# A change to a kernel

A Trainium2 kernel in raw Bass. Each change is traced through the code before it is run; then its result is given, and at the end why.

## The inputs

From the reference program:

~~~python
D_MODEL = 1024
BATCH = 1
SEQ = 256
DEPTH = 2
CONV_DIM = 512
CONV_WIDTH = 3
NSA_HEADS = 8
NSA_GROUPS = 2
HEADS_PER_GROUP = NSA_HEADS // NSA_GROUPS
HEAD_DIM = 64
ROT_DIM = HEAD_DIM // 4
ROPE_THETA = 500000.0
CMP_BLOCK = 32
CMP_STRIDE = 16
CMP_HIDDEN = 256
SLC_BLOCK = 64
N_SELECT = 16
WINDOW = 512
MEM_LEN = 256
MEM_HEADS = 4
MEM_HEAD_DIM = 128
D_FF = 2816
Q_BLOCK = 128
EPS = 1e-6
NEG = -1e30
BIG = 1e30
SPLIT_SIZES = (CONV_DIM, CONV_DIM, CONV_DIM, NSA_HEADS * HEAD_DIM, 6 * NSA_GROUPS * HEAD_DIM, 3 * NSA_HEADS, MEM_HEADS * MEM_HEAD_DIM, 3 * D_MODEL)
MIX_IN = 3 * CONV_DIM + NSA_HEADS * HEAD_DIM + 6 * NSA_GROUPS * HEAD_DIM + 3 * NSA_HEADS + MEM_HEADS * MEM_HEAD_DIM + 3 * D_MODEL
RMS_EPS = 1e-6
SSD_HEAD_DIM = 64
SSD_D_INNER = D_MODEL
SSD_HEADS = SSD_D_INNER // SSD_HEAD_DIM
SSD_GROUPS = 4
SSD_D_STATE = 128
SSD_CONV = 4
SSD_CHUNK = 256
SSD_CONV_DIM = SSD_D_INNER + 2 * SSD_GROUPS * SSD_D_STATE
DIL_HEAD_DIM = 64
DIL_HEADS_PER_GROUP = 8
def setup_inputs(seed=0):
    out = dict(first_inputs(seed))
    for name, value in second_inputs(seed + 1).items():
        if name != "x":
            out[name + "_2"] = value
    return out
def setup_inputs(seed=0):
    import zlib
    import numpy as np
    out = dict(_drawn_inputs(seed))
    spreads = {}
    factors = {'mem_norm': 6.194,
     'cmp_pos_k': 8.0,
     'cmp_k_b1': 31.362,
     'cmp_v_b1': 8.0,
     'even_conv_b_2': 8.0,
     'even_ssd_norm_w_2': 2.826,
     'even_q_norm_2': 8.0,
     'even_k_norm_2': 8.0,
     'odd_norm_w_2': 8.0,
     'odd_q_norm_2': 8.0,
     'odd_k_norm_2': 8.0}
    for name, (base, spread) in spreads.items():
        noise = np.random.default_rng([zlib.crc32(name.encode()), seed]).standard_normal(out[name].shape)
        drawn = base * np.exp(spread * noise) if base else spread * noise
        out[name] = jnp.asarray(drawn.astype(out[name].dtype))
    for name, factor in factors.items():
        out[name] = (out[name] * factor).astype(out[name].dtype)
    return out
~~~

## The kernel

This version passes the check below. Parts that the changes do not touch are left out, as marked.

~~~python
from contextlib import ExitStack
import concourse.bass as bass
import numpy as np
from concourse import mybir
F32 = mybir.dt.float32
F32R = mybir.dt.float32r
I32 = mybir.dt.int32
ALU = mybir.AluOpType
ACT = mybir.ActivationFunctionType
AX = mybir.AxisListType
P = 128
SEQ, NT = 256, 2
D, KD = 1024, 8
DEPTH = 2
FF = 2816
FT = FF // P
# ... lines 17 to 28 left out
CHUNK, SLOTS = 3072, 4
# ... lines 30 to 57 left out
UNIT, HIGHS = CHUNK // 3, 6
# ... lines 59 to 66 left out
EARLY_GATES = 4
# ... lines 68 to 75 left out
LAYER_SPLIT = [*range(U_FFN1, U_FFN1 + N_FFN), *AB_UNITS, *CMP_UNITS, *GATE_UNITS, *BRANCH_UNITS, *OUT_UNITS,
# ... lines 77 to 103 left out
    for kind, first, n in (("gate", U_GATE, N_GATE), ("branch", U_BRANCH, N_BRANCH)):
# ... lines 105 to 128 left out
def occupants(units, used, before):
# ... lines 130 to 132 left out
    for u in units:
# ... lines 134 to 136 left out
        free_at.append(max(last[place(u)] + 1, 1 - HIGHS))
# ... lines 138 to 141 left out
BANKS = {"G": 2, "T": 2, "Y": 4}
FIRST_BANK = {"G": 0, "T": 2, "Y": 4}
# ... lines 144 to 149 left out
MIX_UNITS = [("mem", h, 0) for h in range(4)] + [("nsa", a, branch) for a in range(4) for branch in range(2)]
# ... lines 151 to 159 left out
def gates_at(s):
    first = EARLY_GATES + 2 * min(s, 8) + max(min(s, len(MIX_UNITS)) - 8, 0)
    return range(first, first + (2 if s < 8 else 1 if s < len(MIX_UNITS) else 0))
class Jobs:
    def __init__(self):
        self.turn = dict.fromkeys(BANKS, 0)
        self.count = [0] * 8
        self.number = {}
    def add(self, ring, *name):
        at = FIRST_BANK[ring] + self.turn[ring] % BANKS[ring]
        self.turn[ring] += 1
        self.put(at, *name)
    def put(self, bank, *name):
        self.number[name] = (bank, self.count[bank])
        self.count[bank] += 1
    def norm(self, name):
        for i in range(NT):
            for half in range(2):
                self.add("T", "norm", name, i, half)
# ... lines 179 to 181 left out
    def attention(self, tag, units):
        lag, outputs = LAG[tag], 0
        for s in range(len(units) + lag + 1):
# ... lines 185 to 187 left out
            if tag == "mix":
                for n in gates_at(s):
                    self.put(6 + n % 2, "gate", *divmod(n, 3))
            if 0 <= s - lag < len(units):
                for b in range(BRANCHES[units[s - lag][0]]):
                    self.add("T", "PT", tag, s - lag, b)
            if s > lag and units[s - lag - 1][2] == 0:
                if tag == "mix":
                    self.put(4 + outputs % 2, "PV", tag, s - lag - 1)
                else:
                    self.add("Y", "PV", tag, s - lag - 1)
                outputs += 1
    def ffn(self, f):
# ... lines 201 to 206 stand in the diff
def layer_jobs():
    j = Jobs()
    for h in range(3):
        j.add("G", "mk", h)
    j.ffn(0)
    j.add("G", "mk", 3)
    j.norm("mix")
    for i in range(NT):
# ... lines 215 to 217 left out
    for kind, at in ROPED:
        j.add("T", "rot", kind, at)
# ... lines 220 to 225 left out
    for name in (("hidT", 0), ("hidT", 1), ("cmp_kv",), ("cmp_S", 0), ("cmp_S", 1), ("cmp_PT",)):
        j.add("T", *name)
# ... lines 228 to 235 left out
def tail_jobs():
# ... lines 237 to 244 left out
    for i in range(NT):
        j.add("T", "dt", i)
    for n in range(4):
        j.add("T", "xs", n)
    for n in range(12):
        j.add("T", "qkT", "dil", n)
    for g in range(4):
        j.add("G", "cb", g)
    for name in ("acs", "acsT"):
        j.add("T", name)
    j.four("scan")
    for t in range(4):
        j.put(2 + t % 2, "eg", t)
    for i in range(NT):
        j.put(2 + i, "eb", 8, i)
# ... lines 260 to 262 left out
    for n in range(4):
        j.add("T", "yT", n)
# ... lines 265 to 269 left out
    for n in range(8):
        j.add("T", "qkT", "moba", n)
# ... lines 272 to 279 left out
FRONT = Jobs()
FRONT.norm("mem")
LAYER, TAIL = layer_jobs(), tail_jobs()
# ... lines 283 to 302 left out
def build(nc, weights, par, par2, const, posts, x_in, mem_in, pos_in, out):
    ctx = ExitStack()
    with ctx:
        def sb(name, shape, dt=F32):
            return ctx.enter_context(nc.sbuf_tensor(name, shape, dt))
        def sem(name):
            return ctx.enter_context(nc.semaphore(name))
# ... lines 310 to 314 left out
        full = [sem(f"full{b}") for b in range(8)]
        free = [sem(f"free{b}") for b in range(8)]
        lay = [0]
        class Job:
            def __init__(self, *name, plus=0):
                part = FRONT if name in FRONT.number else LAYER if name in LAYER.number else TAIL
                self.at, n = part.number[name]
                self.bank = psum[:, self.at, :]
                layers_done = DEPTH if part is TAIL else lay[0]
                before = 0 if part is FRONT else layers_done * LAYER.count[self.at] + FRONT.count[self.at]
                self.round = before + n + plus
                self.full, self.free = full[self.at], free[self.at]
            def wait_empty(self, eng):
                eng.wait_ge(self.free, self.round + 1)
            def wait_full(self, eng):
                eng.wait_ge(self.full, self.round + 1)
            def wait_emptied(self, eng):
                eng.wait_ge(self.free, self.round + 2)
# ... lines 333 to 335 left out
        class Split:
            def __init__(self, u, it=0):
                tail = u >= U_EVEN
                table, room = (TAIL_SPLIT, TAIL_ROOM) if tail else (LAYER_SPLIT, LAYER_ROOM)
                if not tail and u >= 3 * LAYER_CHUNKS:
                    n = table.index(u - 3 * LAYER_CHUNKS)
                    free_at = len(LAYER_SPLIT) + room[n]
                    n += len(LAYER_SPLIT)
                else:
                    n = table.index(u)
                    free_at = room[n]
                before, rounds = ((DEPTH * len(LAYER_SPLIT), 0) if tail else
                                  (lay[0] * len(LAYER_SPLIT), lay[0] * (LAYER_CHUNKS // SLOTS)))
                before = before + it * (3 * SLOTS)
                self.slot, part = u // 3 % SLOTS, slice(u % 3 * UNIT, (u % 3 + 1) * UNIT)
                self.arrived = 16 * (rounds + it + (u // 3 // SLOTS + 1))
                self.room = before + (free_at + HIGHS)
                self.count = before + (n + 1)
                self.raw, self.low = ring[:, self.slot, part], ring_r[:, self.slot, part]
                kind, at = place(u)
                self.high = {"ring": highs, "cmp": cmp_highs, "gate": gate_highs, "branch": branch_highs, "out": out_highs,
                             "even_out": even_highs, "odd_out": odd_highs, "held": held_highs}[kind][at]
                if kind == "held":
                    self.low = held_lows[at]
# ... lines 360 to 363 left out
        def high_part(eng, u, it=0):
            unit = Split(u, it)
            eng.wait_ge(w_full[unit.slot], unit.arrived)
            eng.wait_ge(h_room, unit.room)
            eng.activation(unit.high, unit.raw, ACT.Copy).then_inc(h_ready, 1)
        def low_part(eng, u, it=0):
# ... lines 370 to 375 stand in the diff
            eng.tensor_tensor(hL[:, i, ks, :], h_whole[:, i, ks, :], hH[:, i, ks, :].bitcast(F32), ALU.subtract)\
                .then_inc(nL_ready[i], 1)
        def two_names(name, shape):
            with nc.sbuf_tensor(name, shape, F32) as plain:
                pass
            return plain, sb(name + "_r", shape, F32R)
        ring, ring_r = two_names("ring", [P, SLOTS, CHUNK])
# ... lines 383 to 385 left out
        cst = sb("cst", [P, n_const])
        pars = sb("pars", [P, DEPTH * n_par])
        pl = sb("pl", [P, n_par])
        p2 = sb("p2", [P, n_par2])
        def C(name):
            return cst[:, cst_at[name][0]:cst_at[name][1]]
        def A(name):
            return pl[:, par_at[name][0]:par_at[name][1]]
        def A2(name):
# ... lines 395 to 402 stand in the diff
        ss, std, rstd = small[:, 2:4], small[:, 4:6], small[:, 6:8]
        pss, pstd, prstd = small[:, 8:10], small[:, 10:12], small[:, 12:14]
        mx3 = small[:, 16:28].rearrange("p (u n) -> p u n", u=2)
        nmx = small[:, 28:36].rearrange("p (u n) -> p u n", u=2)
        sm = small[:, 36:44].rearrange("p (u n) -> p u n", u=2)
        rs = small[:, 44:52].rearrange("p (u n) -> p u n", u=2)
        act, act_r = two_names("act", [P, 2, 2, SEQ])
        sil, gT = act[:, 0], act[:, 1]
        Sb = sb("Sb", [P, 2, 3 * 384])
        PTs, PTs_r = two_names("PTs", [P, 2, 3 * 384])
        Sflat = Sb[:, :, :].rearrange("p u n -> p (u n)")
        PTflat = PTs[:, :, :].rearrange("p u n -> p (u n)")
        junk = Sflat[:, 0:D]
        REGION = 22700
        region, region_r = two_names("region", [P, REGION])
# ... lines 418 to 452 left out
        s2 = Space(PTflat, 2304)
# ... lines 454 to 461 left out
        xtok = r2.take(NT, D)
# ... lines 463 to 473 left out
        ebuf = PTflat[:, 0:4 * 384].rearrange("p (u h t) -> p u h t", u=2, h=2)
        square, turning = PTflat[:, 0:DIL_H * HD], PTflat[:, DIL_H * HD:DIL_H * HD + 4 * DIL_H * ROT]
        ysb = xbcT[:, 0:8, :].rearrange("p (i f) t -> p i (f t)", i=NT)
        yt = xbcT[:, 8:16, :].rearrange("p (i f) t -> p i (f t)", i=NT)
        xdt = ysb
        ogT = xbcT[:, 0:8, :]
        odd_qkT = region[:, 17408:17408 + 16 * SEQ].rearrange("p (t s) -> p t s", t=16)
        H_ring = region_r[:, 0:HIGHS * UNIT]
# ... lines 482 to 487 stand in the diff
        gate_highs = [region_r[:, at_h:at_h + UNIT], region_r[:, at_h + UNIT:at_h + 2 * UNIT],
                      act_r[:, :, :, :].rearrange("p a b t -> p (a b t)"),
                      region_r[:, at_q:at_q + UNIT]]
        cmp_highs = [gpost_r[:, 0, :]]
        flat_parts = region_r[:, at_y + CF * SEQ:at_y + CF * SEQ + 2 * 16 * 4 * NCMP]\
# ... lines 493 to 506 left out
        even_highs = [region_r[:, at_xtok:at_xtok + UNIT], region_r[:, at_xtok + UNIT:at_xtok + 2 * UNIT],
                      hH_buffer[:, 0:UNIT], hH_buffer[:, UNIT:2 * UNIT], None, None, None,
# ... lines 509 to 516 left out
        branch_highs = [buffer[:, half * UNIT:(half + 1) * UNIT]
                        for buffer in (hH_buffer, xs_r[:, :, :].rearrange("p i n -> p (i n)")) for half in range(2)]
# ... lines 519 to 521 left out
        def gated_parts(f, t):
            if f and t >= FT - 3:
                return g_late[:, t - (FT - 3), 0], g_late[:, t - (FT - 3), 1]
            return gH[:, t % 2], gL[:, t % 2]
        w_full = [sem(f"w_full{s}") for s in range(SLOTS)]
        w_used = [sem(f"w_used{s}") for s in range(SLOTS)]
        h_ready, l_ready = sem("h_ready"), sem("l_ready")
# ... lines 529 to 535 stand in the diff
        gp_full = [sem(f"gp_full{s}") for s in range(2)]
        ident_in, const_in, par_in, par2_in = (sem(n) for n in ("ident_in", "const_in", "par_in", "par2_in"))
        x_here, mem_here, pos_here = sem("x_here"), sem("mem_here"), sem("pos_here")
        x_ready = sem("x_ready")
        std_ready = sem("std_ready")
        root_ready = sem("root_ready")
        xs_ready = sem("xs_ready")
        post_std = sem("post_std")
        sil_ready = sem("sil_ready")
# ... lines 545 to 561 left out
        class Own:
            def __init__(self, eng, counted, per_layer):
                self.eng, self.sem, self.per_layer = eng, counted, per_layer
                self.n = self.before = 0
# ... lines 566 to 568 left out
            def settle(self):
                self.eng.wait_ge(self.sem, self.before + lay[0] * self.per_layer + self.n)
            def layers_begin(self):
                self.before, self.n = self.n, 0
            def layer_ends(self):
                assert self.n == self.per_layer, (self.sem, self.n)
        def layers(eng, body, counter=None):
            if counter is not None:
                counter.layers_begin()
            for index in range(DEPTH):
# ... lines 579 to 581 left out
                body()
# ... lines 583 to 587 left out
        def repeat(eng, n, body):
            with eng.Fori(0, n) as index:
                body(index)
# ... lines 591 to 624 left out
        def _(sp):
            lay[0] = 0
            first = P + 1
            sp.dma_start(rope_out[:, 0, :].bitcast(I32), pos_in[0].partition_broadcast(P)).then_inc(pos_here, 16)
            sp.dma_start(cst[:, 0:first], const[:, 0:first]).then_inc(ident_in, 16)
            sp.dma_start(xs[:, :, :], mem_in).then_inc(mem_here, 16)
# ... lines 631 to 634 left out
            sp.dma_start(cst[:, first:], const[:, first:]).then_inc(const_in, 16)
# ... lines 636 to 649 left out
        def _(pool):
# ... lines 651 to 658 left out
            def body():
# ... lines 660 to 667 left out
            layers(pool, body)
        @block.tensor
        def _(pe):
            lay[0] = 0
            used = []
            def mm(bank, lhsT, rhs, start, stop, signal=None):
                ins = pe.matmul(bank, lhsT, rhs, start=start, stop=stop)
                if signal is not None:
                    ins.then_inc(signal, 1)
                elif used:
                    ins.then_inc(used.pop(0), 1)
            def turn(bank, tile, signal=None):
                ins = pe.transpose(bank, tile, ident)
                if signal is not None:
                    ins.then_inc(signal, 1)
                elif used:
                    ins.then_inc(used.pop(0), 1)
            def chunk(n, plus=0):
                pe.wait_ge(w_full[n % SLOTS], 16 * (chunk_round(n) + plus + 1))
# ... lines 687 to 691 left out
            def norm(name, k, tiles=range(NT)):
                for i in tiles:
                    pe.wait_ge(xs_ready, NT * k + i + 1)
                    for half in range(2):
                        job = Job("norm", name, i, half)
                        job.wait_empty(pe)
                        for kk in range(4):
                            f = 4 * half + kk
                            turn(job.bank[:, kk * P:(kk + 1) * P], xs[:, i, f * P:(f + 1) * P],
# ... lines 701 to 703 left out
            def feature_tile(job, w, rhs, k=KD):
                job.wait_empty(pe)
                for kk in range(k):
                    mm(job.bank[:, 0:SEQ], w[:, kk * P:(kk + 1) * P], rhs[:, kk, :],
# ... lines 708 to 711 left out
            def products(out, lhs, rhs, start, stop, signal=None):
                pairs = ((0, 0), (0, 1), (1, 0))
                for n, (a, b) in enumerate(pairs):
                    mm(out, lhs[a], rhs[b], start and n == 0, stop and n == 2, signal if n == 2 else None)
            def split_tile(job, half, u, signal, it=0):
                unit = Split(u, it)
                to = job.bank[:, half * SEQ:(half + 1) * SEQ].rearrange("p (i t) -> p i t", i=NT)
                pe.wait_ge(h_ready, unit.count)
                for kk in range(KD):
                    w = unit.high[:, kk * P:(kk + 1) * P]
                    mm(to, w, hH[:, :, kk, :], kk == 0, False)
                    mm(to, w, hL[:, :, kk, :], False, False)
                pe.wait_ge(l_ready, unit.count)
# ... lines 725 to 730 stand in the diff
                used.append(h_room)
            def ffn(f, k):
                at = U_FFN2 if f else U_FFN1
                if f == 0:
                    pe.wait_ge(hm_ready, lay[0] + 1)
                    w = chunk(AT_KEYS)
# ... lines 737 to 741 left out
                        feature_tile(Job("mk", h), w[:, h * MTILE:], hmT)
                    used.append(w_used[AT_KEYS % SLOTS])
                    parted(k - 1)
                outs = [Job(("ffn_out", f), j) for j in range(4)]
                def up(t, it=0):
# ... lines 747 to 759 stand in the diff
                    for j, out_job in enumerate(outs):
                        i, half = j // 2, j % 2
                        if first:
                            out_job.wait_empty(pe)
                        products(out_job.bank, [g[:, t % 2, i * P:(i + 1) * P] for g in (gH, gL)],
                                 [w[:, half * 512:(half + 1) * 512] for w in (unit.high, unit.low)],
                                 first, last, out_job.full if last else h_room if j == 3 else None)
                    if last:
                        used.extend((w_used[u // 3 % SLOTS], h_room))
                both = [Job("ff", f, i) for i in range(NT)]
                def rows(i, some):
                    for kk in some:
                        unit = Split(at + kk // 2)
                        if i == 0:
                            pe.wait_ge(l_ready, unit.count)
# ... lines 775 to 778 left out
                        products(both[i].bank, [h[:, i, kk, :] for h in (hH, hL)],
                                 [w[:, kk % 2 * 512:(kk % 2 + 1) * 512] for w in (unit.high, unit.low)],
                                 kk == 0, kk == KD - 1, both[i].full if kk == KD - 1 else None)
                        if i and kk % 2:
                            used.append(h_room)
                        if i and kk == 5:
                            used.append(w_used[at // 3 % SLOTS])
                def turned(i):
                    both[i].wait_emptied(pe)
                    job = Job("gT", i)
                    job.wait_empty(pe)
                    for t in range(2):
                        turn(job.bank[:, t * P:(t + 1) * P], gT[:, i, t * P:(t + 1) * P], job.full if t else None)
                def first_down(i):
                    Job("gT", i).wait_emptied(pe)
                    unit = Split(at + 4)
                    pe.wait_ge(l_ready, unit.count)
                    for half in range(2):
                        outs[2 * i + half].wait_empty(pe)
                        products(outs[2 * i + half].bank, [g[:, 0, i * P:(i + 1) * P] for g in (gH, gL)],
                                 [w[:, half * 512:(half + 1) * 512] for w in (unit.high, unit.low)],
                                 True, False, h_room if i and half else None)
                if f == 0:
                    up(0)
                    up(1)
                    down(0, first=True)
# ... lines 805 to 807 left out
                    rows(1, range(0, 4))
                    turned(0)
                    rows(1, range(4, KD))
                    first_down(0)
                    turned(1)
                    first_down(1)
# ... lines 814 to 820 stand in the diff
                        out_job = outs[2 * i + half]
                        products(out_job.bank, [g[:, i * P:(i + 1) * P] for g in gated_parts(f, t)],
                                 [w[:, half * 512:(half + 1) * 512] for w in (unit.high, unit.low)],
                                 False, last, out_job.full if last else h_room if i and half else None)
                def body(it):
                    for c in range(SLOTS):
                        up(2 + c, it)
                        down(1 + c, it)
                if f == 0:
                    repeat(pe, (FT - 2) // SLOTS, body)
                    down(FT - 1, last=True)
                else:
                    repeat(pe, (FT - 2) // SLOTS - 1, body)
                    for t in range(FT - 4, FT):
                        up(t)
                        down_rows(t - 1, 0)
                    down_rows(FT - 1, 0)
                    for t in range(FT - 5, FT):
                        down_rows(t, 1)
                    used.extend((w_used[(at + LATE[-1]) // 3 % SLOTS], h_room))
            def attention(tag, units, q_of, k_of, v_of, extra=None, before=None):
                base = unit_base(tag)
                def pair_scores(s):
# ... lines 844 to 846 left out
                    for n in range(NT):
                        for b, job in enumerate(jobs):
                            mm(job.bank[:, n * P:P + n * SEQ], q_of(s, b)[:, n * P:(n + 1) * P],
                               k_of(s, b)[:, 0:(n + 1) * P], True, True, job.full if n else None)
                def scores(s, branches):
# ... lines 852 to 856 left out
                    for b in branches:
# ... lines 858 to 860 left out
                        if kind == "mem":
                            for i in range(NT):
                                mm(job.bank[:, i * SEQ:(i + 1) * SEQ], q[:, i * P:(i + 1) * P], k,
                                   True, True, job.full if i else None)
                        else:
                            mm(job.bank[:, 0:P], q[:, 0, :], k[:, 0, :], True, True)
                            mm(job.bank[:, P:3 * P].rearrange("p (i t) -> p i t", i=NT), q[:, 1, :], k, True, True, job.full)
# ... lines 868 to 944 left out
            def mixer(k):
# ... lines 946 to 980 left out
                pe.wait_ge(l_ready, Split(U_B + N_B - 1).count)
# ... lines 982 to 1006 left out
                for c in range(2):
# ... lines 1008 to 1010 left out
                    for n in range(4):
                        u = CMP_UNITS[4 * c + n]
                        unit = Split(u)
                        for part, (ready, w) in enumerate(((h_ready, unit.high), (l_ready, unit.low))):
                            pe.wait_ge(ready, unit.count)
                            for j in range(4):
                                first, last = n == part == j == 0, n == j == 3 and part
# ... lines 1018 to 1079 left out
                for m in range(KD):
                    for b in range(3):
# ... lines 1082 to 1087 left out
                        pe.wait_ge(l_ready, unit.count)
# ... lines 1089 to 1106 left out
            def project_rows(name, first, k, parts, before, i, some):
                jobs = [Job(name, 2 * i + half) for half in range(2)]
                for n in some:
                    unit = Split(first + n)
                    if i == 0:
                        before(n)
                        pe.wait_ge(l_ready, unit.count)
# ... lines 1114 to 1124 left out
            def token_block(name, c, u, last, weave=lambda j: None):
                jobs = [Job(name, c, i) for i in range(NT)]
                for kk in range(KD):
                    unit = Split(u + kk // 2)
                    if kk % 2 == 0:
                        pe.wait_ge(l_ready, unit.count)
# ... lines 1131 to 1156 left out
            def body():
# ... lines 1158 to 1173 left out
            def first_rows(i, some):
                for kk in some:
                    u = even_unit("eb", 0, kk // 2)
                    unit, job = Split(u), Job("eb", 0, i)
                    if i == 0:
                        pe.wait_ge(l_ready, unit.count)
# ... lines 1180 to 1202 left out
            pe.wait_ge(l_ready, unit.count)
# ... lines 1204 to 1248 left out
            def last_rows(n):
                u = even_unit("eb", 8, n)
                unit = Split(u)
                pe.wait_ge(l_ready, unit.count)
# ... lines 1253 to 1324 left out
            def odd_first(i):
                job = Job("ob", 0, i)
                job.wait_empty(pe)
                for kk in range(KD):
                    u = U_OB + kk // 2
                    unit = Split(u)
                    if i == 0:
                        pe.wait_ge(l_ready, unit.count)
# ... lines 1333 to 1354 left out
            def out_gates(s):
                if s <= last:
                    split_feature(Job("og", s), U_OA + s)
                    if s % 3 == 2 or s == last:
                        used.append(w_used[(AT_OA + s // 3) % SLOTS])
# ... lines 1360 to 1373 left out
        def _(act_):
# ... lines 1375 to 1378 left out
            def norm(k, source=x, after=None, tiles=range(NT)):
                for i in tiles:
# ... lines 1381 to 1387 left out
                    act_.activation(std[:, i:i + 1], ss[:, i:i + 1], ACT.Sqrt, bias=eps, scale=1.0 / D)\
                        .then_inc(std_ready, 1)
            def scale_first(n):
                act_.wait_ge(root_ready, n)
                act_.activation(xs[:, 0, :], x[:, 0, :], ACT.Copy, scale=rstd[:, 0:1]).then_inc(xs_ready, 1)
            def post(name, weight, tiles=range(NT), doubled=False):
                for i in tiles:
# ... lines 1395 to 1399 left out
                    act_.activation(pstd[:, i:i + 1], pss[:, i:i + 1], ACT.Sqrt,
                                    bias=eps4 if doubled or weight == 0.5 else eps,
                                    scale=1.0 / (D * weight**2))\
                        .then_inc(post_std, 1)
            def split(first, lo, hi):
                for u in range(first + lo, first + hi):
                    high_part(act_, u)
            def norm_parts(name, tiles=range(NT)):
                for i in tiles:
                    for half in range(2):
                        Job("norm", name, i, half).wait_emptied(act_)
                        act_.activation(hH[:, i, 4 * half:4 * half + 4, :],
                                        h_whole[:, i, 4 * half:4 * half + 4, :], ACT.Copy).then_inc(nH_ready, 1)
            def ffn(f, k):
                if f == 0:
                    memory_keys(0)
                    memory_keys(1)
                    norm_parts(("ffn", f))
                first = U_FFN2 if f else U_FFN1
                split(first, made_ahead(f), HIGHS)
                if f == 0:
# ... lines 1421 to 1442 stand in the diff
                if f == 0:
                    post(("ffn_out", f), 0.5)
                    return
                final = lay[0] == DEPTH - 1
                split(next_unit(), 0, AHEAD if final else 1)
                post(("ffn_out", f), 0.5, [0])
# ... lines 1449 to 1453 left out
                if final:
                    act_.wait_ge(par2_in, 16)
                    norm_parts("even", [0])
                    split(U_EVEN, AHEAD_N, HIGHS - 1)
# ... lines 1458 to 1460 left out
            def copy(job, dst, src, func=ACT.Copy, **kw):
                job.wait_full(act_)
                act_.activation(dst, src, func, **kw).then_inc(job.free, 1)
# ... lines 1464 to 1466 left out
            def attention(tag, units, extra=None):
# ... lines 1468 to 1479 left out
                def evacuate(s, branches):
                    kind = units[s][0]
                    for b in branches:
                        job = Job("PT", tag, s, b)
                        if b == 0 and s >= 2:
                            before, a, branch = units[s - 2]
                            if before == "nsa" and branch == 0:
# ... lines 1487 to 1501 left out
            def mixer(k):
# ... lines 1503 to 1544 left out
                for m in range(2):
                    ins = act_.activation(hk[:, m, :], job.bank[:, m * P:m * P + 2 * NCMP],
                                          ACT.Gelu_apprx_tanh, bias=A("b1k")[:, m:m + 1])
                    if m:
                        ins.then_inc(job.free, 1)
# ... lines 1550 to 1553 left out
                for m in range(2):
                    for g in range(2):
# ... lines 1556 to 1558 left out
                        if m and g:
                            ins.then_inc(job.free, 1)
# ... lines 1561 to 1594 left out
                def branch_high(g):
# ... lines 1596 to 1603 left out
                    act_.activation(yH[:, a:b, :], y_whole[:, a:b, :], ACT.Copy).then_inc(yH_ready, 1)
# ... lines 1605 to 1611 left out
                def merged_high(g):
                    a, b = MERGED_GROUPS[g]
                    act_.wait_ge(merged, KD * lay[0] + b)
                    act_.activation(mergedH[:, a:b, :], mergedT[:, a:b, :], ACT.Copy).then_inc(mH_ready, 1)
# ... lines 1616 to 1634 left out
            act_.activation(small[:, 14:15], eps, ACT.Copy).then_inc(h_room, HIGHS - 1)
# ... lines 1636 to 1639 left out
            def body():
# ... lines 1641 to 1729 left out
            act_.activation(egT, egT, ACT.Silu).then_inc(z_ready, 1)
            def mixed_high(kk):
                for head in (2 * (kk - 8), 2 * (kk - 8) + 1):
                    Job("PV", "dil", head).wait_emptied(act_)
                act_.activation(evenH[:, kk, :], even_mixedT[:, kk, :], ACT.Copy).then_inc(eH_ready, 1)
# ... lines 1735 to 1782 left out
            def mixed_high(p):
                Job("PV", "moba", p).wait_emptied(act_)
                act_.activation(oddH[:, p, :], odd_mixedT[:, p, :], ACT.Copy).then_inc(oH_ready, 1)
            def out_gates(s):
# ... lines 1787 to 1795 left out
                if s in OG_SILU:
# ... lines 1797 to 1799 left out
                    act_.activation(ogT[:, a:b, :], ogT[:, a:b, :], ACT.Silu).then_inc(og_ready, 1)
# ... lines 1801 to 1804 left out
        def _(dve):
            lay[0] = 0
            own = Own(dve, sem("dve_own"), DVE_OWN)
            def scaled(i, k, source=x):
# ... lines 1809 to 1811 left out
                dve.tensor_scalar(xs[:, i, :], source[:, i, :], rstd[:, i:i + 1], None, ALU.mult)\
                    .then_inc(xs_ready, 1)
            def norm(name, k, gain, dst=None, scale=None, tiles=range(NT)):
                def turned(i, half):
                    job = Job("norm", name, i, half)
                    job.wait_full(dve)
                    if dst is None:
                        to = h_whole[:, i, 4 * half:4 * half + 4, :]
                    else:
                        to = dst[:, 4 * half:4 * half + 4, i * P:(i + 1) * P]
                    tiles = job.bank.rearrange("p (k t) -> p k t", k=4)
                    if gain is None:
                        ins = dve.tensor_copy(to, tiles)
                    else:
                        ins = dve.tensor_tensor(to, tiles, bc(gain[:, 4 * half:4 * half + 4], 2, P), ALU.mult)
                    ins.then_inc(job.free, 1)
                if scale == "first":
# ... lines 1829 to 1844 left out
            def split(first, lo, hi):
                for u in range(first + lo, first + hi):
                    low_part(dve, u)
            def post(name, p, slot, loads, tiles=range(NT)):
                dve.wait_ge(gp_full[slot], 16 * loads)
                for i in tiles:
# ... lines 1851 to 1854 left out
                    for half, job in enumerate(jobs):
                        cols = slice(half * 512, (half + 1) * 512)
                        dve.scalar_tensor_tensor(xs[:, i, cols], job.bank, prstd[:, i:i + 1], gpost[:, slot, cols],
                                                 ALU.mult, ALU.mult).then_inc(job.free, 1)
                    for job in jobs:
                        job.wait_emptied(dve)
                    dve.tensor_tensor(x[:, i, :], x[:, i, :], xs[:, i, :], ALU.add).then_inc(x_ready, 1)
            def ffn(f, k, gain):
                if f == 0:
                    norm(("ffn", f), k, gain, scale="first" if lay[0] else "early")
                first = U_FFN2 if f else U_FFN1
                ahead = made_ahead(f)
# ... lines 1867 to 1883 stand in the diff
                    dve.tensor_tensor(gT[:, i, :], sil[:, i, :], job.bank[:, SEQ:2 * SEQ], ALU.mult).then_inc(job.free, 1)
                def first_parts(i):
                    job = Job("gT", i)
                    before = lay[0] * (2 * FT) + (f * FT + i)
                    cols = slice(i * P, (i + 1) * P)
                    job.wait_full(dve)
                    for t in range(2):
                        dve.tensor_copy(gH[:, t, cols], job.bank[:, t * P:(t + 1) * P]).then_inc(g_steps, 1)
                    dve.wait_ge(g_steps, 2 * before + 2)
                    dve.tensor_tensor(gL[:, :, cols], job.bank[:, 0:SEQ].rearrange("p (t n) -> p t n", t=2),
                                      gH[:, :, cols].bitcast(F32), ALU.subtract).then_inc(job.free, 1)
                def lows(c, it):
                    for n in range(3):
                        low_part(dve, first + HIGHS + 3 * c + n, it)
                if f == 0:
                    def body(it):
                        for c in range(SLOTS):
                            gated(c, it)
                            lows(c, it)
                    repeat(dve, (FT - 2) // SLOTS, body)
                    gated(FT - 2)
                    gated(FT - 1)
                else:
                    def body(it):
                        for c in range(SLOTS):
                            lows(c, it)
                            gated(2 + c, it)
# ... lines 1911 to 1915 left out
                    repeat(dve, (FT - 2) // SLOTS - 1, body)
                    for t in range(FT - 4, FT):
                        for n in range(3):
                            low_part(dve, first + HIGHS + 3 * (t - 2) + n)
                        gated(t)
            def attention(tag, units, evacuate, extra=None, gate_low=lambda n: None):
                base = unit_base(tag)
                def front(s):
# ... lines 1924 to 1928 left out
                    for b in range(BRANCHES[kind]):
                        job = Job("S", tag, s, b)
                        job.wait_full(dve)
                        if kind == "mem":
                            own(dve.tensor_reduce(m[:, 0:2], job.bank.rearrange("p (i n) -> p i n", i=NT), AX.X, ALU.max))
                            dve.tensor_copy(S_[:, 0:512], job.bank).then_inc(job.free, 1)
# ... lines 1935 to 1937 left out
                        if kind == "dil":
                            to, at = [(b * P, P), (384 + b * SEQ, SEQ)], (b, 3 + b)
                        else:
                            to, at = [(b * 384, P), (b * 384 + P, SEQ)], (2 * b, 2 * b + 1)
                        for i, ((o, n), c) in enumerate(zip(to, at)):
# ... lines 1943 to 1945 left out
                            if i:
                                ins.then_inc(job.free, 1)
# ... lines 1948 to 1991 left out
            def mixer(k, p):
# ... lines 1993 to 2001 left out
                def rotated():
# ... lines 2003 to 2010 left out
                    dve.tensor_tensor(rt[:, r % 2, 1, :], job.bank[:, 0:SEQ], sinT, ALU.mult).then_inc(job.free, 1)
# ... lines 2012 to 2015 left out
                for n, (kind, at) in enumerate(MIX_TILES):
# ... lines 2017 to 2022 left out
                    if kind == "cg":
# ... lines 2024 to 2027 left out
                        dve.tensor_tensor(c_[:, 2:2 + SEQ], job.bank[:, 0:SEQ], usb[:, at % 2, :], ALU.mult)\
                            .then_inc(job.free, 1)
# ... lines 2030 to 2034 left out
                    elif kind == "bg":
                        job.wait_full(dve)
                        own.settle()
                        dve.tensor_tensor(yconvT[:, at, :], job.bank[:, 0:SEQ], cacc[:, at % 2, :], ALU.mult)\
                            .then_inc(job.free, 1)
                    elif kind in ("kc", "vc"):
# ... lines 2041 to 2043 left out
                        for g in range(2):
                            own_rows = slice(g * HD, (g + 1) * HD)
                            for odd in range(2):
# ... lines 2047 to 2049 left out
                                for jh in range(2):
# ... lines 2051 to 2053 left out
                                    if g and odd and jh:
                                        ins.then_inc(job.free, 1)
# ... lines 2056 to 2062 left out
                        dve.tensor_tensor(flat_parts[:, c, :, 1, :], whole, flat_parts[:, c, :, 0, :].bitcast(F32),
                                          ALU.subtract).then_inc(flat_ready, 1)
# ... lines 2065 to 2073 left out
                for i in range(NT):
# ... lines 2075 to 2077 left out
                    for g in range(2):
                        ins = dve.tensor_tensor(cs[:, i, 4 * g:4 * g + 4, :], s4[:, g], bc(add[:, i], 1, 4), ALU.add)
                        if g:
                            ins.then_inc(job.free, 1)
# ... lines 2082 to 2088 left out
                dve.tensor_tensor(flat_cs, flat_cs, bc(cstat[:, 0, :], 2, NCMP), ALU.subtract).then_inc(cmp_sub, 1)
# ... lines 2090 to 2111 left out
                def evacuate(unit, job, rows):
                    kind, a, g = unit
                    y = ymemT if kind == "mem" else ynsaT
                    dve.tensor_copy(y[rows, a, :], job.bank[rows, 0:SEQ]).then_inc(job.free, 1)
# ... lines 2116 to 2141 left out
                for m in range(KD):
                    for b in range(3):
# ... lines 2144 to 2154 left out
                        dve.scalar_tensor_tensor(dst, sg[:, 3 * m + b, :], 1.0, job.bank[:, 0:SEQ], ALU.add, ALU.mult)\
                            .then_inc(job.free, 1)
# ... lines 2157 to 2179 left out
            for b in range(8):
                dve.memset(small[:, 56 + b:57 + b], 0.0).then_inc(free[b], 1)
# ... lines 2182 to 2219 left out
            def body():
# ... lines 2221 to 2359 left out
            def states_masked(some):
                for g in some:
                    job = Job("cb", g)
                    job.wait_full(dve)
                    dve.tensor_tensor(cbm[:, g, :], job.bank[:, 0:384], C("reach"), ALU.mult).then_inc(job.free, 1)
# ... lines 2365 to 2397 left out
            def scanned(half):
                cols = slice(half * 512, (half + 1) * 512)
                Job("scan", 2 + half).wait_full(dve)
                for i in range(NT):
                    job = Job("scan", 2 * i + half)
                    job.wait_full(dve)
                    dve.tensor_tensor(ysb[:, i, cols], job.bank, yt[:, i, cols], ALU.add).then_inc(job.free, 1)
            for n in range(9):
# ... lines 2406 to 2411 left out
                if n < 8:
                    job = Job("decay", n)
                    job.wait_full(dve)
                    for hh in range(2):
                        h = 2 * n + hh
                        for i in range(NT):
# ... lines 2418 to 2421 left out
                            if hh and i:
                                ins.then_inc(job.free, 1)
# ... lines 2424 to 2431 left out
            def even_out(unit, job, rows):
                _, h, _ = unit
                dve.tensor_tensor(even_mixedT[rows, 8 + h // 2, :], job.bank[rows, 0:SEQ], egT[rows, h // 2, :],
                                  ALU.mult).then_inc(job.free, 1)
# ... lines 2436 to 2469 left out
            def turned_states(n):
# ... lines 2471 to 2473 left out
                dve.tensor_tensor(even_mixedT[:, 4 * half:4 * half + 4, i * P:(i + 1) * P],
                                  job.bank.rearrange("p (k t) -> p k t", k=4),
                                  bc(A2("gssd")[:, 4 * half:4 * half + 4], 2, P), ALU.mult).then_inc(job.free, 1)
            def states_low(n):
# ... lines 2478 to 2480 left out
                dve.tensor_tensor(evenL[:, some, cols], even_mixedT[:, some, cols], evenH[:, some, cols].bitcast(F32),
                                  ALU.subtract).then_inc(eL_ready, 1)
# ... lines 2483 to 2499 left out
            def residual(name, banks=range(4)):
                for j in banks:
                    job = Job(name, j)
                    job.wait_full(dve)
                    to = x[:, j // 2, j % 2 * 512:(j % 2 + 1) * 512]
                    dve.tensor_tensor(to, to, job.bank, ALU.add).then_inc(job.free, 1)
# ... lines 2506 to 2533 left out
            def odd_out(unit, job, rows):
                _, p, _ = unit
                dve.wait_ge(og_ready, 1 + sum(p >= b for _, b in OG_SILU.values()))
                dve.tensor_tensor(odd_mixedT[:, p, :], job.bank[:, 0:SEQ], ogT[:, p, :], ALU.mult).then_inc(job.free, 1)
# ... lines 2538 to 2720 left out
~~~

## The check

Each version is built for the chip and then run in the instruction-level simulator with its race detector on. The run must end, and the outputs must be finite and agree with the reference within bounds. A version can fail by a data race, a semaphore race, a deadlock, NaN or inf, wrong values, a read of memory that it has not written, or a refusal by the build. The simulator fills memory that was never written with NaN and refuses most reads of bytes that still belong to an earlier tile. The race detector takes semaphore waits and drains, with what follows from them, as order. Queue order serves between TensorE's matmuls and transposes, except in the row-tile case below; on another engine it does not order a compute instruction's write after an earlier compute instruction's read, whatever the distance. It also counts as data races, when nothing orders them, two engines on one PSUM bank and 32-partition quadrant, reads included; two matmuls from different row tiles of one tiling mode into one bank and quadrant; and two Pool instructions in which different Q7 cores both read or both write the same 16 partitions, the cores being counted from each operand's start partition. A wait on an engine's compute instruction covers its earlier compute instructions. Most reads of SBUF or PSUM bytes last written under another tensor's name are refused, padding included.

## Change 1, to the kernel above

~~~diff
--- before.py
+++ after.py
@@ -201,6 +201,8 @@
         self.norm(("ffn", f))
         for t in range(FT):
             self.add("G", "ff", f, t)
+            if t >= (NT if f else 0):
+                self.put(2 + t % 2, "fu", f, t)
         for i in range(NT if f else 0):
             self.add("T", "gT", i)
         self.four(("ffn_out", f))
@@ -370,6 +372,8 @@
             unit = Split(u, it)
             eng.wait_ge(h_ready, unit.count)
             eng.tensor_tensor(unit.low, unit.raw, unit.high.bitcast(F32), ALU.subtract).then_inc(l_ready, 1)
+        def parts_made(f, t, it=0):
+            return lay[0] * (2 * FT - NT) + it * SLOTS + (f * (FT - NT) + t + 1)
         def input_low(eng, k, i, half):
             eng.wait_ge(nH_ready, 4 * (k - 1) + (2 * i + half + 1))
             ks = slice(4 * half, 4 * half + 4)
@@ -395,8 +399,9 @@
             return p2[:, par2_at[name][0]:par2_at[name][1]]
         ident = C("ident")
         x = sb("x", [P, NT, D])
-        xs, xs_r = two_names("xs", [P, NT, D])
-        hH_buffer = sb("hH", [P, NT * D], F32R)
+        low_high, low_high_r = two_names("xs", [P, 2 * NT, D])
+        xs, xs_r = low_high[:, 0:NT, :], low_high_r[:, 0:NT, :]
+        hH_buffer = low_high_r[:, NT:2 * NT, :].rearrange("p i n -> p (i n)")
         gpost, gpost_r = two_names("gpost", [P, 2, D])
         small = sb("small", [P, 96])
         eps, eps4 = small[:, 0:1], small[:, 1:2]
@@ -482,6 +487,7 @@
         highs = [H_ring[:, s * UNIT:(s + 1) * UNIT] for s in range(HIGHS)]
         def parts(ap):
             return ap.rearrange("p (i k t) -> p i k t", i=NT, k=KD)
+        h_both = low_high_r[:, :, :].rearrange("p c (k t) -> p c k t", k=KD)
         hH = parts(hH_buffer)
         hL = parts(xs_r[:, :, :].rearrange("p i n -> p (i n)"))
         h_whole = parts(xs[:, :, :].rearrange("p i n -> p (i n)"))
@@ -529,7 +535,8 @@
         h_room = sem("h_room")
         nH_ready, nL_ready = sem("nH_ready"), [sem(f"nL_ready{i}") for i in range(NT)]
         yH_ready, yL_ready = sem("yH_ready"), sem("yL_ready")
-        g_steps = sem("g_steps")
+        g_steps, gL_ready, half_ready = sem("g_steps"), sem("gL_ready"), sem("half_ready")
+        halves = PTflat[:, 0:4 * SEQ].rearrange("p (t n s) -> p t n s", t=2, n=2)
         mH_ready, mL_ready = sem("mH_ready"), sem("mL_ready")
         eH_ready, eL_ready = sem("eH_ready"), sem("eL_ready")
         oH_ready, oL_ready = sem("oH_ready"), sem("oL_ready")
@@ -725,6 +732,16 @@
                 for kk in range(KD):
                     mm(to, unit.low[:, kk * P:(kk + 1) * P], hH[:, :, kk, :], False, kk == KD - 1,
                        signal if kk == KD - 1 else None)
+            def wide_tile(job, u, signal, it=0):
+                unit = Split(u, it)
+                to = job.bank.rearrange("p (c t) -> p c t", c=2 * NT)
+                pe.wait_ge(h_ready, unit.count)
+                for kk in range(KD):
+                    mm(to, unit.high[:, kk * P:(kk + 1) * P], h_both[:, :, kk, :], kk == 0, False)
+                pe.wait_ge(l_ready, unit.count)
+                for kk in range(KD):
+                    mm(to[:, NT:2 * NT, :], unit.low[:, kk * P:(kk + 1) * P], hH[:, :, kk, :], False, kk == KD - 1,
+                       signal if kk == KD - 1 else None)
             def split_feature(job, u):
                 job.wait_empty(pe)
                 split_tile(job, 0, u, job.full)
@@ -747,13 +764,16 @@
                     job = Job("ff", f, t, plus=2 * it)
                     job.wait_empty(pe)
                     ua, ub = at + (3 * t - 1 if t else 0), at + (3 * t if t else 1)
-                    split_tile(job, 0, ua, h_room, it)
+                    wide_tile(job, ua, job.full, it)
+                    used.append(h_room)
                     if ua % 3 == 2:
                         used.append(w_used[ua // 3 % SLOTS])
-                    split_tile(job, 1, ub, job.full, it)
+                    job = Job("fu", f, t, plus=2 * it)
+                    job.wait_empty(pe)
+                    wide_tile(job, ub, job.full, it)
                     used.append(h_room)
                 def down(t, it=0, first=False, last=False):
-                    Job("ff", f, t, plus=2 * it).wait_emptied(pe)
+                    pe.wait_ge(gL_ready, parts_made(f, t, it))
                     u = at + (3 * t + 4 if t < FT - 1 else 3 * t + 2)
                     unit = Split(u, it)
                     pe.wait_ge(l_ready, unit.count)
@@ -814,7 +834,7 @@
                 def down_rows(t, i):
                     unit = Split(at + (3 * t + 4 if t < FT - 1 else 3 * t + 2))
                     if i == 0:
-                        Job("ff", f, t).wait_emptied(pe)
+                        pe.wait_ge(gL_ready, parts_made(f, t))
                         pe.wait_ge(l_ready, unit.count)
                     last = t == FT - 1
                     for half in range(2):
@@ -1421,22 +1441,32 @@
                     memory_keys(2)
                 table(ACT.Silu)
                 def silu(t, it=0):
-                    job = Job("ff", f, t, plus=2 * it)
+                    gate_, job = (Job(name, f, t, plus=2 * it) for name in ("ff", "fu"))
+                    gate_.wait_full(act_)
+                    act_.activation(halves[:, t % 2, 0, :], gate_.bank[:, 0:SEQ], ACT.Copy).then_inc(half_ready, 1)
+                    gate_.wait_emptied(act_)
+                    act_.activation(sil[:, t % 2, :], gT[:, t % 2, :], ACT.Silu).then_inc(sil_ready, 1)
                     job.wait_full(act_)
-                    act_.activation(sil[:, t % 2, :], job.bank[:, 0:SEQ], ACT.Silu).then_inc(sil_ready, 1)
+                    act_.activation(halves[:, t % 2, 1, :], job.bank[:, 0:SEQ], ACT.Copy).then_inc(half_ready, 1)
+                def silu_highs(t, it=0):
+                    silu(t, it)
+                    for n in range(3):
+                        high_part(act_, first + HIGHS + 3 * t + n, it)
                 def body(it):
                     for c in range(SLOTS):
-                        silu(c, it)
-                        for n in range(3):
-                            high_part(act_, first + HIGHS + 3 * c + n, it)
+                        silu_highs(f * NT + c, it)
                 if f == 0:
                     repeat(act_, (FT - 2) // SLOTS, body)
                 else:
-                    repeat(act_, (FT - 2) // SLOTS - 1, body)
-                    for t in range(FT - 6, FT - 2):
-                        silu(t)
+                    for i in range(NT):
+                        job = Job("ff", f, i)
+                        job.wait_full(act_)
+                        act_.activation(sil[:, i, :], job.bank[:, 0:SEQ], ACT.Silu).then_inc(sil_ready, 1)
                         for n in range(3):
-                            high_part(act_, first + HIGHS + 3 * t + n)
+                            high_part(act_, first + HIGHS + 3 * i + n)
+                    repeat(act_, (FT - 2) // SLOTS - 2, body)
+                    for t in range(FT - 8, FT - 2):
+                        silu_highs(t)
                 silu(FT - 2)
                 silu(FT - 1)
                 table(ACT.Sqrt)
@@ -1867,17 +1897,21 @@
                 dve.wait_ge(l_ready, Split(first + ahead).count - 1)
                 split(first, ahead, HIGHS)
                 def gated(t, it=0):
-                    job = Job("ff", f, t, plus=2 * it)
+                    gate_, job = (Job(name, f, t, plus=2 * it) for name in ("ff", "fu"))
                     before = lay[0] * (2 * FT) + it * SLOTS + (f * FT + t)
-                    dve.wait_ge(sil_ready, before + 1)
                     g = gT[:, t % 2, :]
                     high, low = gated_parts(f, t)
-                    dve.tensor_tensor(g, sil[:, t % 2, :], job.bank[:, SEQ:2 * SEQ], ALU.mult).then_inc(g_steps, 1)
+                    dve.wait_ge(half_ready, 2 * parts_made(f, t, it) - 1)
+                    dve.tensor_tensor(g, halves[:, t % 2, 0, :], gate_.bank[:, SEQ:2 * SEQ], ALU.add).then_inc(gate_.free, 1)
+                    dve.wait_ge(sil_ready, before + 1)
+                    dve.wait_ge(half_ready, 2 * parts_made(f, t, it))
+                    dve.tensor_tensor(g, halves[:, t % 2, 1, :], job.bank[:, SEQ:2 * SEQ], ALU.add).then_inc(job.free, 1)
+                    job.wait_emptied(dve)
+                    dve.tensor_tensor(g, sil[:, t % 2, :], g, ALU.mult).then_inc(g_steps, 1)
                     dve.wait_ge(g_steps, 2 * before + 1)
                     dve.tensor_copy(high, g).then_inc(g_steps, 1)
                     dve.wait_ge(g_steps, 2 * before + 2)
-                    dve.tensor_tensor(low, g, high.bitcast(F32), ALU.subtract)\
-                        .then_inc(job.free, 1)
+                    dve.tensor_tensor(low, g, high.bitcast(F32), ALU.subtract).then_inc(gL_ready, 1)
                 def first_gated(i):
                     job = Job("ff", f, i)
                     dve.wait_ge(sil_ready, lay[0] * (2 * FT) + (f * FT + i) + 1)
~~~

### Trace

**Step 1. The hunks in order.**
- `Jobs.ffn`: adds jobs `("fu", f, t)` on banks 2 and 3 through `put`, for t ≥ 0 (f=0) or t ≥ 2 (f=1). `gT` is still added after the loop.
- `parts_made`: new count for `gL_ready` and `half_ready`.
- Allocation: `xs` and `hH` become the halves of one [P, 4, 1024] tensor with two names.
- `h_both`: [P, 4, 8, 128] view over both halves.
- Semaphores `gL_ready` and `half_ready`; `halves`, 1024 columns of `PTflat`.
- `wide_tile`: a 512-column moving operand, one full bank per unit.
- `up`: gate in the `ff` bank, up in the `fu` bank. `down` and `down_rows` wait on `gL_ready`.
- ACT `silu`: copies the low columns out, then Silu from `gT`. The f=1 loop is peeled differently.
- DVE `gated`: two adds, a multiply, the high copy, the low subtract.

**Step 2. Is `wide_tile` arithmetically right?** `to` is the bank as four blocks of 128. With c = 0,1 equal to hL and c = 2,3 equal to hH, columns 0:256 receive Wh·hL and columns 256:512 receive Wh·hH. The second loop adds Wl·hH to `to[:, NT:2 * NT, :]`. Each matmul outputs 512 or 256 fp32, within one 2 KiB bank. The start flag on kk=0 covers the whole bank. The low columns never get a stop flag, but the Trainium skill's PSUM page says `last_mm` has no observable effect on hardware. Adding columns 0:256 to 256:512 gives the same three products as before.

**Step 3. Names and bytes for the merged tensor.** hL and hH were written through `_r` views, and are now written under the one name `xs_r`. `h_both` reads that name. `xs` still covers chunks 0 and 1 only, and the total size is unchanged (4096 columns). `hH_buffer` merges (i n) with stride 1024 over 1024 elements, so it is contiguous. This closes.

**Step 4. f=0, first trips.** `up(0)` fills `ff` 0 and then `fu` 0. ACT waits for `ff` full, writes `halves[:,0,0]` and sets `half_ready` to 1. DVE waits for `2*1-1 = 1` and adds into `gT[:,0]`, one SBUF and one PSUM input, which respects the one-PSUM-input limit; it frees `ff`. ACT passes `gate_.wait_emptied`, runs Silu from `gT`, waits for `fu` full, copies, and sets `half_ready` to 2. DVE then waits for `sil_ready` and 2, overwrites g (after ACT's read, through `sil_ready`), waits for its own free, and multiplies. Both engines read each bank in an order fixed by `half_ready`. No collision.

**Step 5. Reuse at t and t−2 in f=0.** `halves[:,t%2,0]` is rewritten only after `ff` t is full, which needs `ff` t−2 freed by its reader; likewise slot 1 with `fu`. `gT` at t is written after PE's `up(t)`, and PE issued `down(t-2)` before it, which waited for `gL_ready` of t−2. `sil` is rewritten after `gate_.wait_emptied`, an increment by DVE that covers its earlier multiply. Closed by those waits.

**Step 6. Counts in the repeat.** One trip has four tiles, hence two jobs per bank, and `plus=2*it` matches for both `ff` and `fu`. `parts_made` for f=0, t=21 is 22; for f=1, t=2 it is 20+3 = 23; t=21 gives 42 = 2·22−2 per layer. These agree. The ACT split for f=1 is t = 0,1, then 3·4 tiles (2..13), then 14..19, then 20 and 21, so all 22 are covered.

**Step 7. h_room delayed by `used.append(h_room)`.** The increment of `ua` rides on the next unsignalled matmul, the first of `ub`, after `fu` empty. ACT's highs after tile t−3 fill units 3t−3..3t−1, reusing slots of units up to 3t−7, all finished before `up(t)`. No circular wait here.

**Step 8. Do the bank rounds of f=1 follow execution order?** `Job` takes its round from `self.number[name] = (bank, self.count[bank])`, hence from the order of `add` and `put`. For f=1 the list is: four norm jobs in T, then t = 0..21 with `fu` for t = 2..21, and only then `self.add("T", "gT", i)`. Even t = 2,4,…,20 gives 10 `fu` jobs on bank 2; odd t = 3,…,21 gives 10 on bank 3. The T ring owns exactly banks 2 and 3 (`FIRST_BANK` 2, `BANKS` 2), so each `gT` is placed behind 10 `fu` rounds of its bank.

**Step 9. When does PE reach `gT`?** In f=1 the printed order is `rows(1, range(0, 4))`, `turned(0)`, `rows(1, range(4, KD))`, `first_down(0)`, `turned(1)`, `first_down(1)`, and afterwards `repeat(pe, (FT - 2) // SLOTS - 1, body)`, whose first call is `up(2, 0)`. Lines 805–807 are left out, but the first tile of that repeat is t=2, so the `fu` jobs lie after `turned`. Let R be a `gT` bank's round before the `fu` jobs. Before the change `wait_empty` asked for `free >= R + 1`, which the norm jobs' release supplies. Now `job.wait_empty(pe)` asks for `free[bank] >= R + 10 + 1`.

**Step 10. Could anything else supply those ten?** The `fu` frees come from `gated(t)` on DVE, `...ALU.add).then_inc(job.free, 1)`, for t ≥ 2. That needs `half_ready` from ACT after `gate_.wait_full` and `job.wait_full`, hence PE's `up(2)`, which sits behind `turned(0)` in PE's stream. DVE in turn stops no later than `first_parts`, at `job.wait_full(dve)` on `gT`. ACT, after its two direct Silu calls, stops at `gate_.wait_full` for t=2. The free counters of banks 2 and 3 get one increment per job plus the initial one from the memset, so there is no surplus. Conversely, `fu` t=2 expects only `free >= R + 1`; its numbering precedes `gT`, the reverse of the code. The three streams wait on each other.

**Step 11. Remaining places.** `halves` lies in `PTflat`, shared with attention probabilities; f=0 runs before the mixer and f=1 after it. In f=1 the ACT writes there follow `ff` 2 full; what PE waits for before `ff` 2 relative to the last PV reads lies partly in left-out lines. PV precedes on PE's in-order queue, so nothing printed shows a race. `first_gated` keeps `sil_ready`, whose per-layer total of 2·FT is unchanged.

**Step 12. Weighing.** The f=0 half of the change holds on the printed lines. The f=1 half numbers `gT` behind ten `fu` rounds per bank while PE performs `gT` first. This is met in the first layer's second feed-forward on every schedule. The forecast is that PE stops in `turned(0)` at the wait on `free` of bank 2 or 3, and ACT and DVE stop behind it: a deadlock.

Verdict before the run: it deadlocks (chance of passing: 3 in 100).

### Result

The version deadlocked.

~~~text
DeadlockException: Deadlock detected!
simulate(): machine quiescent with 44 timeline(s) still parked — deadlock:
  core 0 I-10242: parked on SemWait { wait: SyncWait { sync_type: semaphore, id: 126, ant_name: Some("h_room"), wait_mode: sem_ge_imm, wait_value: Some(153), wait_reg: None }, receive_overhead_ns: 8 }
  core 0 I-13314: parked on SemWait { wait: SyncWait { sync_type: semaphore, id: 102, ant_name: Some("full2"), wait_mode: sem_ge_imm, wait_value: Some(46), wait_reg: None }, receive_overhead_ns: 7 }
  core 0 I-133: parked on SemWait { wait: SyncWait { sync_type: semaphore, id: 127, ant_name: Some("nH_ready"), wait_mode: sem_ge_imm, wait_value: Some(13), wait_reg: None }, receive_overhead_ns: 35 }
[cut]
~~~

## Trying a fix

Steps 8 to 10 found this. The cut message's `full2 >= 46` is likely DVE's wait for `gT` 0, and `h_room >= 153` an ACT `high_part`, both behind PE's `turned(0)`. A repair must number `gT` after the norm and before every `fu`; only `Jobs.ffn` sets that.

~~~diff
--- before.py
+++ after.py
@@ -200,10 +200,10 @@
     def ffn(self, f):
         self.norm(("ffn", f))
+        for i in range(NT if f else 0):
+            self.add("T", "gT", i)
         for t in range(FT):
             self.add("G", "ff", f, t)
             if t >= (NT if f else 0):
                 self.put(2 + t % 2, "fu", f, t)
-        for i in range(NT if f else 0):
-            self.add("T", "gT", i)
         self.four(("ffn_out", f))
 def layer_jobs():
~~~

`gT` then takes the round straight after the norm's, and `fu` 2 and 3 wait for the release in `first_parts`, which PE, ACT and DVE all reach first. Bank totals, the T ring's turn and the G ring stay as they were. The remaining risk is a fault in the second feed-forward that the deadlock hid: `halves` over bytes of `PTflat` used in left-out lines, or the shifted split of ACT's loop. The printed waits cover both. Chance of passing: 85 in 100.

The patched version passed the check.

The run confirms that numbering `gT` first ends the deadlock and that nothing it hid fails the check; the patched version was not run on a chip. The patch cures the fault, adds no wait, gives up no part of the change, and no other printed table needs mending. The forecast's "The printed waits cover both" is too strong: uses of `PTflat` lie in left-out lines. Both readings of the parked waits were likewise likely, not shown. Also, the release in `first_parts` is DVE's, after PE's transposes: no printed ACT line waits on or signals the `gT` job, and ACT takes part through the direct Silu that `first_gated` waits for.

## Why change 1 failed

`Job` takes its round from listing order, so on each bank the order of `add` and `put` has to be the order of execution. The rule comes from the code's numbering. Before the change no job on banks 2 and 3 was listed between the norm and `gT`, which matched PE's order. A chip would hang too, since engines there meet only through semaphores (not run).

The trace in hindsight. The forecast was right, by the right cause. Steps 8 and 9 decided it, with step 10 but for the sentence below.

Step 10 is false in "ACT, after its two direct Silu calls, stops at `gate_.wait_full` for t=2". The `ff` 1 job signals full at `kk == KD - 1`, in `rows(1, range(4, KD))`, behind `turned(0)`; at most one direct Silu completes. The printed `h_room` park likely puts ACT in the `high_part` calls after it.

Step 3 is false for hH in "were written through `_r` views": it was its own tensor, `sb("hH", ...)`.

The `PTflat` doubt in step 11 rested partly on left-out lines. The pass of the patched version settles it for the checker.

To carry over. When a change adds or moves jobs on banks that other jobs use, and rounds are numbered by listing order, compare the listing order with each engine's issue order bank by bank, in every variant of the loop.
